# A change to a kernel

A Trainium2 kernel in raw Bass. Each change is traced through the code before it is run; then its result is given, and at the end why.

## The inputs

From the reference program:

~~~python
D_MODEL = 1024
BATCH = 1
SEQ = 256
DEPTH = 2
DEC_BATCH = 8
DEC_SEQ = 1
PAST_LEN = 2048
PAGE_SIZE = 128
N_META = 16
NH_M = 4
DH_M = 128
W_M = NH_M * DH_M
MLSTM_CHUNK = 128
C_CONV = 512
CONV_W = 31
H_A = 8
KV_A = 2
DH_A = 64
ROT_DIM = DH_A // 4
ROPE_THETA = 500000.0
WINDOW = 128
ATTN_BLOCK = WINDOW
D_FF = 2816
FFN_CONV_W = 3
IN_SIZES = (W_M, W_M, W_M, NH_M, NH_M, W_M, C_CONV, C_CONV, H_A * DH_A, KV_A * DH_A, KV_A * DH_A, 3 * D_MODEL)
IN_COLS = sum(IN_SIZES)
RMS_EPS = 1e-6
LN_EPS = 1e-5
kernel_name = "hybrid_mlstm_conformer_swa_step"
_drawn_inputs = setup_inputs
def setup_inputs(seed: int = 0) -> dict:
    key = jax.random.key(seed)
    ks = list(jax.random.split(key, 40))
    def nrm(shape, scale):
        return scale * jax.random.normal(ks.pop(), shape, jnp.float32)
    wb = min(WINDOW, PAST_LEN)
    d = {}
    d['x_prompt'] = nrm((BATCH, SEQ, D_MODEL), 1.0)
    d['x_sample'] = nrm((DEC_BATCH, DEC_SEQ, D_MODEL), 1.0)
    d['state_mlstm_c'] = nrm((DEPTH, DEC_BATCH, NH_M, DH_M, DH_M), 0.05)
    d['state_mlstm_n'] = nrm((DEPTH, DEC_BATCH, NH_M, DH_M), 0.1)
    d['state_mlstm_m'] = nrm((DEPTH, DEC_BATCH, NH_M), 1.0)
    d['state_conv'] = nrm((DEPTH, DEC_BATCH, CONV_W - 1, C_CONV), 0.5)
    d['cache_swa_k'] = nrm((DEPTH, DEC_BATCH, wb, KV_A, DH_A), 1.0)
    d['cache_swa_v'] = nrm((DEPTH, DEC_BATCH, wb, KV_A, DH_A), 1.0)
    d['state_ffn_conv'] = nrm((DEPTH, DEC_BATCH, FFN_CONV_W - 1, D_FF), 1.0)
    d['meta_tokens'] = nrm((N_META, D_MODEL), 1.0)
    d['norm1_g'] = 1.0 + nrm((DEPTH, D_MODEL), 0.02)
    d['w_in'] = nrm((DEPTH, D_MODEL, IN_COLS), D_MODEL ** -0.5)
    d['b_igate'] = nrm((DEPTH, NH_M), 0.1)
    d['b_fgate'] = 3.0 + nrm((DEPTH, NH_M), 0.5)
    d['w_mlstm_out'] = nrm((DEPTH, W_M, D_MODEL), W_M ** -0.5)
    d['w_dconv'] = nrm((DEPTH, CONV_W, C_CONV), CONV_W ** -0.5)
    d['b_dconv'] = nrm((DEPTH, C_CONV), 0.02)
    d['ln_conv_g'] = 1.0 + nrm((DEPTH, C_CONV), 0.02)
    d['ln_conv_b'] = nrm((DEPTH, C_CONV), 0.02)
    d['w_conv_out'] = nrm((DEPTH, C_CONV, D_MODEL), C_CONV ** -0.5)
    d['attn_sinks'] = nrm((DEPTH, H_A), 0.5)
    d['w_attn_out'] = nrm((DEPTH, H_A * DH_A, D_MODEL), (H_A * DH_A) ** -0.5)
    d['b_merge'] = nrm((DEPTH, 3 * D_MODEL), 0.02)
    d['w_out'] = nrm((DEPTH, D_MODEL, D_MODEL), D_MODEL ** -0.5)
    d['norm2_g'] = 1.0 + nrm((DEPTH, D_MODEL), 0.02)
    d['w_ffn_gate'] = nrm((DEPTH, D_MODEL, D_FF), D_MODEL ** -0.5)
    d['w_ffn_up'] = nrm((DEPTH, D_MODEL, D_FF), D_MODEL ** -0.5)
    d['w_ffn_conv'] = nrm((DEPTH, FFN_CONV_W, D_FF), FFN_CONV_W ** -0.5)
    d['b_ffn_conv'] = nrm((DEPTH, D_FF), 0.02)
    d['w_ffn_down'] = nrm((DEPTH, D_FF, D_MODEL), D_FF ** -0.5)
    d['final_norm_g'] = 1.0 + nrm((D_MODEL,), 0.02)
    return d
def setup_inputs(seed=0):
    import zlib
    import numpy as np
    out = dict(_drawn_inputs(seed))
    spreads = {}
    factors = {'attn_sinks': 5.553, 'b_merge': 3.838, 'final_norm_g': 2.797}
    for name, (base, spread) in spreads.items():
        noise = np.random.default_rng([zlib.crc32(name.encode()), seed]).standard_normal(out[name].shape)
        drawn = base * np.exp(spread * noise) if base else spread * noise
        out[name] = __import__('jax').numpy.asarray(drawn.astype(out[name].dtype))
    for name, factor in factors.items():
        out[name] = (out[name] * factor).astype(out[name].dtype)
    return out
~~~

## The kernel

This version passes the check below. Parts that the changes do not touch are left out, as marked.

~~~python
from contextlib import ExitStack
import numpy as np
import concourse.bass as bass
from concourse import mybir
F32 = mybir.dt.float32
F32R = mybir.dt.float32r
ALU = mybir.AluOpType
ACT = mybir.ActivationFunctionType
AX = mybir.AxisListType
P = 128
D_MODEL = 1024
SEQ = 256
DEPTH = 2
NS = 8
PAST_LEN = 2048
N_META = 16
NH_M = 4
# ... lines 18 to 33 left out
NP = N_META + SEQ
T = NP + NS
KD = D_MODEL // P
KC = C_CONV // P
KF = D_FF // P
BLOCKS = [(0, 128), (128, 128), (256, 16)]
# ... lines 40 to 45 left out
GLU_B = GLU_A + C_CONV
Q_A = GLU_B + C_CONV
# ... lines 48 to 54 stand in the diff
for _name, _w in CONST_WIDTHS:
    CONST_AT[_name] = (_at, _at + _w)
# ... lines 57 to 70 left out
def constants():
    c = np.zeros((P, CONST_COLS), np.float32)
    def part(name):
        a, b = CONST_AT[name]
        return c[:, a:b]
# ... lines 76 to 81 left out
    part("cos")[:] = 1.0
    for head in range(2):
        base = head * DH_A
        part("cos")[base:base + half] = np.cos(ang)
        part("cos")[base + half:base + ROT_DIM] = np.cos(ang)
        part("sin")[base:base + half] = -np.sin(ang)
        part("sin")[base + half:base + ROT_DIM] = np.sin(ang)
        for i in range(half):
            part("rot")[base + i, base + half + i] = 1.0
            part("rot")[base + half + i, base + i] = 1.0
    q = np.arange(P)[:, None]
    k = np.arange(P)[None, :]
    part("amask")[:, :P] = np.where(k >= q, 0.0, -MASKED)
# ... lines 95 to 101 stand in the diff
        g, jb = divmod(r, R_A * NS)
        part("half")[r, g * DH_A:(g + 1) * DH_A] = 1.0
        part("eye32")[r, jb] = 1.0
    for b in range(NS):
        part("eye32")[2 * R_A * NS + b, b] = 1.0
# ... lines 107 to 157 left out
RAW_THROUGH = []
for _n in range(N_PIECES):
# ... lines 160 to 165 stand in the diff
TAPS_AT = [BUSY.get(n, 4) if CONV_FROM <= n < CONV_TO else 0 for n in range(N_PIECES)]
assert sum(TAPS_AT) >= KC * CONV_W
# ... lines 168 to 192 left out
Y_BLOCKS = [(N_META, P), (N_META + P, P), (NP, NS)]
def program(nc, ins, outs):
# ... lines 195 to 198 left out
    with ExitStack() as ctx:
        def sb(name, shape, dt=F32):
            return ctx.enter_context(nc.sbuf_tensor(name, shape, dt))
        w_at = (nc.sbuf_base + 31) // 32 * 32
        w_raw = [sb(f"w_raw{i}", [P, 1024]) for i in range(SLOTS)]
        w_lo = [nc.alloc_sbuf_tensor_at(f"w_lo{i}", [P, 1024], F32R, offset=w_at + 4096 * i) for i in range(SLOTS)]
        w_hi = [sb(f"w_hi{i}", [P, 1024], F32R) for i in range(SLOTS)]
        x = sb("x", [P, KD, T])
# ... lines 207 to 218 stand in the diff
        sb("arena", [P, arena_floats])
        def at(name, shape, offset_floats, dt=F32):
            size = int(np.prod(shape[1:]))
            assert offset_floats + size <= arena_floats, (name, offset_floats, size)
            zone[name] = (offset_floats, offset_floats + size)
            return nc.alloc_sbuf_tensor_at(name, shape, dt, offset=arena_at + 4 * offset_floats)
        TK = KC * T
# ... lines 226 to 232 left out
        conv_lo = at("conv_lo", [P, KC, T], o + TK, F32R)
        sig_b = at("sig_b", [P, KC, T], o)
        conv_total = at("conv_total", [P, 2, T], o)
        conv_sq = at("conv_sq", [P, KC, T], o + TK)
        o += 2 * TK
        merged = at("merged", [P, KD, T], o)
        x_squares = at("x_squares", [P, KD, T], o)
        u_pad = at("u_pad", [P, KC, HIST + NP], o)
# ... lines 241 to 246 stand in the diff
        ffn_end = o
        act_hi = at("act_hi", [P, KF, T], 0, F32R)
# ... lines 249 to 252 left out
        qa_t = at("qa_t", [P, R_A, T], o); o += TK
# ... lines 254 to 256 left out
        att_hi = at("att_hi", [P, R_A, T], o, F32R); o += TK
        cache_v_rows = at("cache_v_rows", [P, NS, P], o); o += NS * P
        key_t = at("key_t", [P, NS, P], o)
        att_lo = at("att_lo", [P, R_A, T], o, F32R); o += TK
# ... lines 261 to 275 left out
        kv_rows = at("kv_rows", [P, 4 * P], zone["probs_t"][0])
        o = zone["va_rows"][0]
# ... lines 278 to 285 left out
        conv_raw = at("conv_raw", [120, NS, P], o); o += TK
        qm_t = at("qm_t", [P, NH_M, T], o); o += TK
        vm_t = at("vm_t", [P, NH_M, T], o)
        num_all = at("num_all", [P, NH_M, T], o); o += TK
        o_sig = at("o_sig", [P, NH_M, T], o); o += TK
# ... lines 291 to 297 stand in the diff
        a_row = at("a_row", [4, NP], o + T + NP)
        wt_row = at("wt_row", [4, NP], o + T + 2 * NP); o += TK
# ... lines 300 to 306 left out
        assert o <= zone["cache_k_rows"][0]
        n_rows = at("n_rows", [36, P], zone["km_rows"][0])
        conv_std = at("conv_std", [P, 2, T], zone["km_rows"][0] + P)
        o = zone["o_sig"][0]
# ... lines 311 to 331 left out
        work = [ctx.enter_context(nc.psum_tensor(f"work{i}", [P, 512], F32)) for i in range(5)]
        tile_banks = ps_tile + work[2:5]
        def con(name, rows=P):
            a, b = CONST_AT[name]
            return const[0:rows, a:b]
# ... lines 337 to 340 left out
        def sem(name, per_layer, before=0):
            s = ctx.enter_context(nc.semaphore(name))
            counts[name] = (per_layer, before)
            return s
        def value(name, l, k):
            per_layer, before = counts[name]
            return l * per_layer + before + k
# ... lines 348 to 354 left out
        conv_in = sem("conv_in", 16)
        keys_in = sem("keys_in", 16)
# ... lines 357 to 362 stand in the diff
        stored = sem("stored", 16 * STORES)
        y_stored = sem("y_stored", 0, 64)
# ... lines 365 to 382 left out
        dw_spread = sem("dw_spread", 1)
# ... lines 384 to 400 left out
        hist_ready = sem("hist_ready", 3)
        keys_ready = sem("keys_ready", 2)
# ... lines 403 to 408 stand in the diff
        unit_exp = sem("unit_exp", 30)
        pt_ready = sem("pt_ready", PT_THROUGH[-1])
# ... lines 411 to 418 left out
        masks_ready = sem("masks_ready", 0)
# ... lines 420 to 439 left out
        tap_done = sem("tap_done", KC * CONV_W)
        hist_sum = sem("hist_sum", 5)
# ... lines 442 to 447 stand in the diff
        s_out = sem("s_out", 2)
        s_lo = sem("s_lo", 1)
# ... lines 450 to 480 left out
        ident, ones = con("ident"), con("ones")
        def units_of(u):
            blk, pair = UNITS[u]
            q0, nq = BLOCKS[blk]
            k0 = max(0, q0 - WINDOW)
            nk = q0 + nq - k0
            return blk, pair, q0, nq, k0, nk
# ... lines 488 to 494 stand in the diff
            whole = slot[:, 0:nk * ncol].rearrange("p (k n) -> p k n", k=nk)
            if kind in W_COLS:
# ... lines 497 to 511 left out
            if kind == "down":
                rows = w_ffn_down[l, k0 * P:(k0 + nk) * P, i * ncol:(i + 1) * ncol]
# ... lines 514 to 517 left out
        def _(sp):
# ... lines 519 to 524 left out
            for l in range(DEPTH):
# ... lines 526 to 528 left out
                def load_vectors():
# ... lines 530 to 544 left out
                    sp.dma_start(ffn_raw[:, 0:2, :], hist[0:2 * P].rearrange("(i p) c -> p i c", p=P)).then_inc(ffn_in, 16)
                    sp.dma_start(ffn_raw[0:NS * 2 * KF - 2 * P, 2, :], hist[2 * P:NS * 2 * KF]).then_inc(ffn_in, 16)
                def load_states():
# ... lines 548 to 551 left out
                    with nc.allow_non_contiguous_dma(reason="a few words"):
# ... lines 553 to 555 left out
                        sp.dma_start(sink_b, attn_sinks[l].rearrange("(a h) -> a h", a=1).to_broadcast([P, H_A])).then_inc(tiny_in, 16)
                        sp.dma_start(sink_s, attn_sinks[l].rearrange("(h a c) -> h a c", a=1, c=1)
                                     .to_broadcast([H_A, NS, 1])).then_inc(tiny_in, 16)
# ... lines 559 to 580 left out
                def store_kv():
                    sp.wait_ge(kv_ready, value("kv_ready", l, 1))
                    sp.dma_start(p_k[l, 0].rearrange("t g d -> t (g d)"), kv_rows[:, 0:P]).then_inc(kv_stored, 16)
# ... lines 584 to 589 stand in the diff
                        sp.dma_start(p_m[l].rearrange("a h -> h a"), m_row[:, NP - 1:NP]).then_inc(stored, 16)
                        sp.dma_start(s_m[l].rearrange("b h -> h b"), m_row[:, NP:T]).then_inc(stored, 16)
# ... lines 592 to 605 left out
                def stores_done():
                    sp.wait_ge(conv_stored, value("conv_stored", l, 32))
                    sp.wait_ge(c_stored[0], value("c_stored0", l, 32))
                    sp.wait_ge(c_stored[1], value("c_stored1", l, 32))
# ... lines 610 to 615 stand in the diff
                         90: [shift_windows], 132: [store_ffn], N_PIECES - 2: [stores_done]}
                for n in range(N_PIECES):
# ... lines 618 to 624 left out
            for half in range(2):
                cols = slice(half * 512, (half + 1) * 512)
# ... lines 627 to 632 left out
        def _(pe):
            mm, turn = nc.tensor.matmul, nc.tensor.transpose
# ... lines 635 to 653 left out
            for l in range(DEPTH):
                def turn_norm():
                    pe.wait_ge(norm_in, value("norm_in", l, 16))
                    mm(work[1][:, 0:KD], vec_raw[0:KD, 0, :], ident[0:KD, 0:KD], start=True, stop=True).then_inc(vec_turned, 1)
# ... lines 658 to 751 left out
                def rotate():
# ... lines 753 to 755 left out
                    for i, bank in enumerate((0, 3, 4, 1, 2)):
# ... lines 757 to 759 left out
                        mm(work[bank][:, 0:T], con("rot"), src, start=True, stop=True).then_inc(rotated, 1)
                def move_f():
                    pe.wait_ge(took_dve, value("took_dve", l, DVE_NO["if", 0] + 1))
                    pe.wait_ge(rope_sin, value("rope_sin", l, 1))
                    mm(work[0][0:64, 0:T], con("sel_f", 8), if_rows[:, :], start=True, stop=True).then_inc(f_moved, 1)
                def turn_kv():
# ... lines 766 to 770 left out
                    turn(work[3][0:NS, 3 * P:4 * P], va_t[:, NP:T], ident).then_inc(kv_turned, 1)
# ... lines 772 to 785 left out
                def turn_sample_scores():
                    pe.wait_ge(s_keys_ready, value("s_keys_ready", l, 1))
                    mm(work[2][0:64, 0:P], s_keys[:, :], ident, start=True, stop=True).then_inc(s_turned, 1)
                def turn_sample_probs():
                    pe.wait_ge(s_self, value("s_self", l, 1))
                    mm(work[1][:, P:P + 64], s_rows[:, 0:P], ident[0:64, 0:64], start=True, stop=True)
                    mm(work[1][:, P + 64:P + 96], con("half", 64), p_self[:, :], start=True, stop=True).then_inc(s_turned, 1)
# ... lines 793 to 801 left out
                def score_unit(u):
                    blk, pair, q0, nq, k0, nk = units_of(u)
                    if u == 0:
                        pe.wait_ge(s_out, value("s_out", l, 2))
                        pe.wait_ge(row_step, value("row_step", l, 1))
# ... lines 807 to 812 left out
                def turn_probs(u):
                    blk, pair, q0, nq, k0, nk = units_of(u)
# ... lines 815 to 827 left out
                def values_unit(u):
                    blk, pair, q0, nq, k0, nk = units_of(u)
# ... lines 830 to 832 left out
                    elif pair == 0:
                        pe.wait_ge(att_lo_ready, value("att_lo_ready", l, blk))
# ... lines 835 to 842 left out
                def turn_ml(i):
                    t0, n = BLOCKS[i]
# ... lines 845 to 853 left out
                    for h in range(NH_M):
                        turn(work[bk][0:n, h * P:(h + 1) * P], km_t[:, h, t0:t0 + n], ident)
                    for h in range(NH_M):
                        m = turn(work[bv][0:n, h * P:(h + 1) * P], vm_t[:, h, t0:t0 + n], ident)
                    m.then_inc(ml_turned, 1)
                def turn_a_wt():
                    pe.wait_ge(dw_ready, value("dw_ready", l, 2))
                    pe.wait_ge(att_lo_ready, value("att_lo_ready", l, 3))
                    for i, (t0, n) in enumerate(BLOCKS):
# ... lines 863 to 872 stand in the diff
                    pe.wait_ge(ml_rows_ready, value("ml_rows_ready", l, 2))
                    pe.wait_ge(v_padded, value("v_padded", l, 1))
                    for h in range(NH_M):
                        turn(work[2][0:STACK, h * P:(h + 1) * P], dk_pad[:, h, :, :].rearrange("p r b -> p (r b)")[:, 0:STACK], ident)
                    for h in range(NH_M):
                        m = turn(work[3][0:STACK, h * P:(h + 1) * P], v_pad[:, h, :, :].rearrange("p r b -> p (r b)")[:, 0:STACK], ident)
                    m.then_inc(sk_turned, 1)
                def outer(i):
# ... lines 881 to 886 left out
                    mm(work[3][:, 0:512], dk_stack[:, h * P:(h + 1) * P],
                       vd[:, 4 * half:4 * half + 4, :].rearrange("p b v -> p (b v)"), start=True, stop=True).then_inc(outer_done, 1)
                def nums_sample(h):
# ... lines 890 to 892 left out
                    for b in range(NS):
                        m = mm(work[4][:, T + h * NS + b:T + h * NS + b + 1], c_head[h % 2][:, b, :], qm_t[:, h, NP + b:NP + b + 1],
                               start=True, stop=True)
                    m.then_inc(nums_done, 1)
                def score_ml(h):
                    if h == 0:
                        pe.wait_ge(km_rows_ready, value("km_rows_ready", l, 3))
# ... lines 900 to 911 stand in the diff
                def nums_prompt(h):
                    pe.wait_ge(ml_p_ready, value("ml_p_ready", l, 2 * h + 2))
# ... lines 914 to 920 left out
                    v = [vm_rows[0:ns, blk, h, 0:P] for blk, ns, _, _, _ in SOURCES]
                    v_one = [vm_rows[0:ns, blk, h, :] for blk, ns, _, _, _ in SOURCES]
                    k = [km_rows[0:ns, blk, h * P:(h + 1) * P] for blk, ns, _, _, _ in SOURCES]
                    for blk, ns, t0, nt, c in SOURCES:
                        mm(work[2][:, t0:NP], v[blk], decay_d[0:ns, c:c + nt], start=(blk == 0), stop=(blk == 2))
                    for blk, ns, t0, nt, c in SOURCES:
                        m = mm(work[2][:, NP:NP + P + 1], k[blk], v_one[blk], start=(blk == 0), stop=(blk == 2),
                               skip_group_check=True)
                    m.then_inc(num_done, 1)
                    rows = slice(32 * h, 32 * h + 32)
# ... lines 931 to 934 left out
                def sum_conv():
                    pe.wait_ge(ml_p_ready, value("ml_p_ready", l, 8))
                    pe.wait_ge(conv_added, value("conv_added", l, 3))
                    mm(work[0][:, 0:T], ones[:, 0:P], conv_total[:, 0, :], start=True, stop=True).then_inc(ln_summed, 1)
                def sum_conv_squares():
                    pe.wait_ge(conv_added, value("conv_added", l, 6))
                    pe.wait_ge(dots_inv, value("dots_inv", l, 1))
                    mm(work[1][:, 0:T], ones[:, 0:P], conv_total[:, 1, :], start=True, stop=True).then_inc(ln_summed, 1)
                def spread_m():
                    pe.wait_ge(ml_p_ready, value("ml_p_ready", l, 8))
                    pe.wait_ge(dw_ready, value("dw_ready", l, 3))
                    mm(work[1][:, 0:T], con("sel32", 4), if_rows[0:4, :], start=True, stop=True).then_inc(m_spread, 1)
                def turn_n():
                    pe.wait_ge(n_kept, value("n_kept", l, 4))
                    pe.wait_ge(c_new, value("c_new", l, 8))
                    mm(work[3][0:36, 0:P], n_all, ident, start=True, stop=True).then_inc(n_turned, 1)
# ... lines 951 to 1029 left out
            for j in range(6):
                half, i = divmod(j, 3)
                t0, n = Y_BLOCKS[i]
# ... lines 1033 to 1046 left out
        def _(act):
            go = nc.scalar.activation
            def root_mean(w_sum, n, eps, src, dst, signal):
                act.wait_ge(*w_sum)
                go(dst, src, ACT.Sqrt, bias=eps, scale=1.0 / n).then_inc(signal, 1)
# ... lines 1052 to 1055 left out
            go(mask_r[:, 0:P], ident, ACT.Copy).then_inc(masks_ready, 1)
# ... lines 1057 to 1060 left out
            for l in range(DEPTH):
                def split_hi(n):
                    act.wait_ge(raw_in[n % SLOTS], value(f"raw_in{n % SLOTS}", l, RAW_THROUGH[n]))
                    r, h, _ = split_views(n, 0, PIECES[n][2])
                    go(h, r, ACT.Copy).then_inc(w_hi_ready, 1)
                def first_norm():
                    root_mean((squares_summed, value("squares_summed", l, 0)), D_MODEL, RMS_EPS, work[0][:, 0:T], rms[:, :], rms_ready)
                    act.wait_ge(vec_turned, value("vec_turned", l, 1))
                    go(vec[:, 0:KD], work[1][:, 0:KD], ACT.Copy).then_inc(vec_ready, 1)
                    split_hi(2)
                    for c in range(KD):
                        act.wait_ge(h_ready, value("h_ready", l, c + 1))
                        go(h_hi[:, c, :], h_full[:, c, :], ACT.Copy).then_inc(h_hi_ready, 1)
                def second_norm_hi(c):
                    f = first_token(l, "out")
                    act.wait_ge(took_dve, value("took_dve", l, DVE_NO["out", c] + 1))
                    go(xg_hi[:, c, f:T], x[:, c, f:T], ACT.Copy, scale=vcol("norm2", c)).then_inc(h_hi_ready, 1)
                def take(tile):
                    kind, t = tile
                    f = first_token(l, kind)
                    if kind == "gate":
# ... lines 1082 to 1084 left out
                        go(last_gates[:, :, t], gate_raw[:, t % 2, T - 10:T], ACT.Copy).then_inc(last_gate_kept, 1)
                        go(gate_buf[:, t % 4, f:T], gate_raw[:, t % 2, f:T], ACT.Identity, bias=vcol("b_ffn", t),
                           scale=vcol("w_ffn", 2 * KF + t)).then_inc(gate_first, 1)
# ... lines 1088 to 1111 left out
                def take_vectors():
                    act.wait_ge(vec_turned, value("vec_turned", l, 2))
                    go(vec[:, KD:VEC_COLS], work[1][:, KD:VEC_COLS], ACT.Copy).then_inc(vec_ready, 1)
                    act.wait_ge(vec_turned, value("vec_turned", l, 3))
                    go(ffn_hist[:, :], work[2][:, 0:NS * 2 * KF], ACT.Copy).then_inc(vec_ready, 1)
                def take_history():
                    for half in range(2):
                        act.wait_ge(conv_turned, value("conv_turned", l, half + 1))
                        go(u_hist[:, 4 * half:4 * half + 4, :, :].rearrange("p b t c -> p (b t c)"), work[3 + half][:, 0:480],
                           ACT.Copy).then_inc(hist_ready, 1)
                def take_conv_rows():
                    act.wait_ge(conv_turned, value("conv_turned", l, 3))
                    go(conv_rows[:, :], work[0][0:HIST, :], ACT.Copy)
                    go(conv_rows_s[:, :], work[3][0:NS, :], ACT.Copy).then_inc(hist_ready, 1)
# ... lines 1126 to 1130 left out
                def take_kv():
                    act.wait_ge(kv_turned, value("kv_turned", l, 1))
                    go(kv_rows[:, 0:2 * P], work[3][:, 0:2 * P], ACT.Copy)
                    go(kv_rows[0:NS, 2 * P:4 * P], work[3][0:NS, 2 * P:4 * P], ACT.Copy).then_inc(kv_ready, 1)
                    act.wait_ge(kv_turned, value("kv_turned", l, 2))
                    go(va_rows[:, 0:2, :].rearrange("p i d -> p (i d)"), work[4][:, 0:2 * P], ACT.Copy)
                    go(va_rows[0:N_META, 2, :], work[4][0:N_META, 2 * P:3 * P], ACT.Copy).then_inc(kv_ready, 1)
                def log_forget():
# ... lines 1139 to 1141 left out
                    go(lf_row[:, :], lf_row[:, :], ACT.Exp, scale=-1.0).then_inc(log_step, 1)
# ... lines 1143 to 1145 left out
                def weights_ml():
                    act.wait_ge(row_step, value("row_step", l, 10))
# ... lines 1148 to 1153 stand in the diff
                    go(s_keys[:, 32:64], work[2][:, P:P + 32], ACT.Copy).then_inc(s_keys_ready, 1)
                def exp_sample():
# ... lines 1156 to 1159 left out
                def take_sample_probs():
                    act.wait_ge(s_turned, value("s_turned", l, 2))
                    go(p_keys[:, :], work[1][:, P:P + 64], ACT.Copy).then_inc(s_p_ready, 1)
                def sample_att_hi():
                    act.wait_ge(s_out, value("s_out", l, 2))
                    go(att_hi[:, :, NP:T], att_s[:, :, :], ACT.Copy).then_inc(att_hi_ready, 1)
                def exp_unit(u):
                    blk, pair, q0, nq, k0, nk = units_of(u)
# ... lines 1168 to 1175 left out
                def take_probs(u):
                    blk, pair, q0, nq, k0, nk = units_of(u)
# ... lines 1178 to 1182 left out
                    for i, (c, n) in enumerate(key_chunks(nk)):
                        go(probs_t[0:n, u % 2, i * 512:i * 512 + R_A * nq], work[2 + i][0:n, 0:R_A * nq], ACT.Copy).then_inc(pt_ready, 1)
                def block_att_hi(blk):
                    q0, nq = BLOCKS[blk]
                    act.wait_ge(pv_done, value("pv_done", l, 4 * blk + 4))
# ... lines 1188 to 1194 left out
                def take_sample_ml():
                    act.wait_ge(sk_turned, value("sk_turned", l, 1))
                    go(dk_stack[:, :], work[2][0:STACK, :], ACT.Copy).then_inc(sk_rows_ready, 1)
                    go(v_stack[:, :], work[3][0:STACK, :], ACT.Copy).then_inc(sk_rows_ready, 1)
# ... lines 1199 to 1206 left out
                def take_nums(h):
                    act.wait_ge(num_done, value("num_done", l, h + 1))
                    go(num_all[:, h, 0:NP], work[2][:, 0:NP], ACT.Copy).then_inc(num_ready, 1)
                    go(c_prompt[:, h, :], work[2][:, NP:NP + P], ACT.Copy).then_inc(c_prompt_ready, 1)
                    go(n_all[:, 32 + h:33 + h], work[2][:, NP + P:NP + P + 1], ACT.Copy).then_inc(n_kept, 1)
# ... lines 1212 to 1214 left out
                def silu_conv():
# ... lines 1216 to 1218 left out
                    for c in range(KC):
                        act.wait_ge(conv_silu, value("conv_silu", l, c + 1))
                        go(conv_hi[:, c, :], uc[:, c, :], ACT.Copy).then_inc(conv_hi_ready, 1)
                def sample_nums():
                    act.wait_ge(nums_done, value("nums_done", l, 4))
                    go(num_all[:, :, NP:T], work[4][:, T:T + 32].rearrange("p (h b) -> p h b", h=NH_M), ACT.Copy).then_inc(num_ready, 1)
# ... lines 1225 to 1228 left out
                def take_n():
                    act.wait_ge(n_turned, value("n_turned", l, 1))
                    go(n_rows[:, :], work[3][0:36, 0:P], ACT.Copy).then_inc(n_ready, 1)
                def ml_his():
                    for h in range(NH_M):
                        act.wait_ge(hm_ready, value("hm_ready", l, h + 1))
                        go(ml_hi[:, h, :], num_all[:, h, :], ACT.Copy).then_inc(ml_hi_ready, 1)
                def merged_his(n):
                    for kind, t in PIECES[n][4]:
                        act.wait_ge(merged_ready, value("merged_ready", l, KD + t + 1))
                        f = first_token(l, kind)
                        go(h_hi[:, t, f:T], merged[:, t, f:T], ACT.Copy).then_inc(merged_hi_ready, 1)
# ... lines 1241 to 1245 left out
                def act_his(n):
                    for kind, t in PIECES[n][4]:
                        f = first_token(l, kind)
                        act.wait_ge(took_dve, value("took_dve", l, DVE_NO["up", t] + 1))
                        go(act_hi[:, t, f:T], gate_buf[:, t % 4, f:T], ACT.Copy).then_inc(act_hi_ready, 1)
                def take_gate_rows():
                    act.wait_ge(gates_turned, value("gates_turned", l, 1))
                    go(gate_rows[:, :, :].rearrange("p i c -> p (i c)"), work[1][0:110, 0:2 * P], ACT.Copy).then_inc(gate_rows_ready, 1)
# ... lines 1254 to 1258 left out
                for n in range(N_PIECES):
# ... lines 1260 to 1279 left out
                        take_conv_rows()
                    if n == 10:
# ... lines 1282 to 1288 stand in the diff
                        take_kv()
                    if n == 18:
# ... lines 1291 to 1297 left out
                        exp_unit(SCORES_AT.index(n - 1))
                    if n in TURN_AT:
# ... lines 1300 to 1305 stand in the diff
                    if n == 42:
                        take_ml_rows(2)
# ... lines 1308 to 1353 left out
        def _(pool):
# ... lines 1355 to 1360 left out
            for l in range(DEPTH):
# ... lines 1362 to 1374 left out
                def rope_cosine():
                    pool.wait_ge(tables_in, 16)
                    for i in range(5):
                        q = qa_t[:, i, :] if i < R_A else ka_t[:, :]
                        pool.wait_ge(rotated, value("rotated", l, i + 1))
                        tt(q, q, con("cos"), ALU.mult).then_inc(rope_cos, 1)
                def scale_c(h):
# ... lines 1382 to 1384 left out
                    tt(c, c, dw_b[:, h, NS:2 * NS].unsqueeze(2).to_broadcast([P, NS, P]), ALU.mult).then_inc(c_scaled, 1)
                def spread_v(h):
# ... lines 1387 to 1390 left out
                    tt(vd[:, :, :], v_stack[:, h * P:(h + 1) * P].bitcast(F32).unsqueeze(1).to_broadcast([STACK, NS, P]),
                       con("eye32", STACK)[:, 0:NS].unsqueeze(2).to_broadcast([STACK, NS, P]), ALU.mult).then_inc(vd_ready, 1)
                def pad_samples():
# ... lines 1394 to 1397 left out
                    tt(v_pad[:, :, :, 0:NS], vm_t[:, :, NP:T].unsqueeze(2).to_broadcast([P, NH_M, 3, NS]),
                       ones[:, 0:96].rearrange("p (h r b) -> p h r b", h=NH_M, r=3), ALU.mult).then_inc(v_padded, 1)
# ... lines 1400 to 1424 left out
        def _(dve):
# ... lines 1426 to 1445 left out
            for l in range(DEPTH):
                def split_lo(n):
                    dve.wait_ge(w_hi_ready, value("w_hi_ready", l, n + 1))
                    r, h, lo = split_views(n, 0, PIECES[n][2])
                    tt(lo, r, h.bitcast(F32), ALU.subtract).then_inc(w_split[n % SLOTS], 1)
                def first_norm():
# ... lines 1452 to 1455 left out
                    def lo(c):
                        dve.wait_ge(h_hi_ready, value("h_hi_ready", l, c + 1))
                        tt(h_lo[:, c, :], h_full[:, c, :], h_hi[:, c, :].bitcast(F32), ALU.subtract).then_inc(h_lo_ready, 1)
# ... lines 1459 to 1463 left out
                def second_norm_lo(c):
# ... lines 1465 to 1469 left out
                    stt(xg_lo[:, c, f:T], x[:, c, f:T], vcol("norm2", c), xg_hi[:, c, f:T].bitcast(F32), ALU.mult, ALU.subtract).then_inc(h_lo_ready, 1)
# ... lines 1471 to 1544 left out
                def conv_sample():
# ... lines 1546 to 1548 left out
                    tt(flat, flat, vcol("w_dconv", 0, 120).unsqueeze(1).to_broadcast([P, NS, 120]), ALU.mult).then_inc(hist_sum, 1)
# ... lines 1550 to 1559 left out
                    tt(dst, dst, vcol("b_dconv", 0, 4).unsqueeze(2).to_broadcast([P, KC, NS]), ALU.add).then_inc(hist_sum, 1)
                def rope():
                    dve.wait_ge(tables_in, 16)
                    for i, bank in enumerate((0, 3, 4, 1, 2)):
# ... lines 1564 to 1568 left out
                        tt(tmp, work[bank][:, 0:T], con("sin"), ALU.mult).then_inc(rope_sin, 1)
# ... lines 1570 to 1576 left out
                def row_stage():
                    steps = [0]
                    def step(ins, wait=True):
                        steps[0] += 1
                        ins.then_inc(row_step, 1)
                        if wait:
                            dve.wait_ge(row_step, value("row_step", l, steps[0]))
# ... lines 1584 to 1595 left out
                    step(tt(d, ig[:, NP:T], m_row[:, NP:T], ALU.subtract), wait=False)
# ... lines 1597 to 1610 left out
                def softmax_sample_2():
# ... lines 1612 to 1619 left out
                    ts(p_self[:, :], con("eye32", 64), s_rows[:, P:P + 1], None, ALU.mult).then_inc(s_self, 1)
                def output_sample():
                    dve.wait_ge(s_pv_done, value("s_pv_done", l, 1))
                    tt(att_s[:, :, :], work[1][:, P + 64:P + 96].rearrange("p (j b) -> p j b", j=R_A),
                       va_t[:, NP:T].unsqueeze(1).to_broadcast([P, R_A, NS]), ALU.mult).then_inc(s_out, 1)
# ... lines 1625 to 1627 left out
                def sample_att_lo():
                    dve.wait_ge(att_hi_ready, value("att_hi_ready", l, 1))
                    tt(att_lo[:, :, NP:T], att_s[:, :, :], att_hi[:, :, NP:T].bitcast(F32), ALU.subtract).then_inc(s_lo, 1)
                def softmax_unit_1(u):
                    blk, pair, q0, nq, k0, nk = units_of(u)
# ... lines 1633 to 1640 left out
                    for g in range(KV_A):
                        stt(scores[0:nq, u % 2, 2 * g * nk:2 * (g + 1) * nk].rearrange("p (j k) -> p j k", j=2),
                            work[g][0:nq, 0:2 * nk].rearrange("p (j k) -> p j k", j=2), DH_A ** -0.5,
                            mask.unsqueeze(1).to_broadcast([nq, 2, nk]), ALU.mult, ALU.add).then_inc(masked, 1)
# ... lines 1645 to 1653 left out
                    tt(rest, sink, top, ALU.subtract).then_inc(unit_max, 1)
                def softmax_unit_2(u):
                    blk, pair, q0, nq, k0, nk = units_of(u)
# ... lines 1657 to 1663 left out
                    tt(s, s, sm[0:nq, 8:12].unsqueeze(2).to_broadcast([nq, R_A, nk]), ALU.mult).then_inc(unit_p, 1)
                def block_att_lo(blk):
                    q0, nq = BLOCKS[blk]
# ... lines 1667 to 1672 stand in the diff
                    dve.tensor_copy(small[0:N_META, 72:80], work[4][0:N_META, 16:24]).then_inc(a_wt_ready, 1)
                def km_weighted(i):
# ... lines 1675 to 1677 left out
                    tt(km_rows[0:n, i, :].rearrange("p (h d) -> p h d", h=NH_M),
                       work[(0, 2, 0)[i]][0:n, :].rearrange("p (h d) -> p h d", h=NH_M),
                       a_wt[0:n, i, 4:8].unsqueeze(2).to_broadcast([n, NH_M, P]), ALU.mult).then_inc(km_rows_ready, 1)
                def sample_dk():
# ... lines 1682 to 1684 left out
                    tt(dk_pad[:, :, :, 0:NS], km_t[:, :, NP:T].unsqueeze(2).to_broadcast([P, NH_M, 3, NS]),
                       dw_b[:, :, 0:NS].unsqueeze(2).to_broadcast([P, NH_M, 3, NS]), ALU.mult).then_inc(dk_ready, 1)
# ... lines 1687 to 1693 left out
                def sample_lows():
                    for k, (stack, bank, rows) in enumerate(((dk_stack, 2, slice(64, 72)), (v_stack, 3, slice(32, 40)))):
                        dve.wait_ge(sk_rows_ready, value("sk_rows_ready", l, k + 1))
                        tt(stack[rows, :], work[bank][rows, :], stack[rows, :].bitcast(F32), ALU.subtract).then_inc(sk_lo_ready, 1)
# ... lines 1698 to 1719 left out
                def conv_los():
                    for c in range(KC):
                        dve.wait_ge(conv_hi_ready, value("conv_hi_ready", l, c + 1))
                        tt(conv_lo[:, c, :], uc[:, c, :], conv_hi[:, c, :].bitcast(F32), ALU.subtract).then_inc(conv_lo_ready, 1)
# ... lines 1724 to 1729 left out
                def divide_nums():
# ... lines 1731 to 1735 left out
                    for h in range(NH_M):
                        dve.wait_ge(ml_hi_ready, value("ml_hi_ready", l, h + 1))
                        tt(ml_lo[:, h, :], num_all[:, h, :], ml_hi[:, h, :].bitcast(F32), ALU.subtract).then_inc(ml_lo_ready, 1)
                def merged_los(n):
                    for kind, t in PIECES[n][4]:
                        dve.wait_ge(merged_hi_ready, value("merged_hi_ready", l, t + 1))
                        f = first_token(l, kind)
                        tt(h_lo[:, t, f:T], merged[:, t, f:T], h_hi[:, t, f:T].bitcast(F32), ALU.subtract).then_inc(merged_lo_ready, 1)
                def act_los(n):
                    for kind, t in PIECES[n][4]:
                        f = first_token(l, kind)
                        dve.wait_ge(act_hi_ready, value("act_hi_ready", l, t + 1))
                        tt(act_lo[:, t, f:T], gate_buf[:, t % 4, f:T], act_hi[:, t, f:T].bitcast(F32), ALU.subtract).then_inc(act_lo_ready, 1)
# ... lines 1749 to 1753 left out
                for n in range(N_PIECES):
# ... lines 1755 to 1781 left out
                    if n - 1 in VALUES_AT[1::2]:
# ... lines 1783 to 1788 stand in the diff
                        km_weighted(0)
# ... lines 1790 to 1840 left out
~~~

## The check

Each version is built for the chip and then run in the instruction-level simulator with its race detector on. The run must end, and the outputs must be finite and agree with the reference within bounds. A version can fail by a data race, a semaphore race, a deadlock, NaN or inf, wrong values, a read of memory that it has not written, or a refusal by the build. The simulator fills memory that was never written with NaN and refuses most reads of bytes that still belong to an earlier tile.

## Change 1, to the kernel above

~~~diff
--- before.py
+++ after.py
@@ -48,7 +48,7 @@
 K_A = Q_A + H_A * DH_A
 G_PRE = K_A + 2 * KV_A * DH_A
 CONST_WIDTHS = [("ident", P), ("ones", NP), ("rot", P), ("cos", T), ("sin", T), ("amask", 2 * P),
-                ("pmask", P), ("sel", NH_M * P), ("sel32", P), ("sel_f", 64),
+                ("pmask", P), ("sel32", P), ("sel_f", 64),
                 ("half", P), ("eye32", R_A * NS)]
 CONST_AT = {}
 _at = 0
@@ -95,7 +95,6 @@
     part("amask")[:, P:] = np.where(k <= q, 0.0, -MASKED)
     part("pmask")[:] = np.where(q <= k, 0.0, MASKED)
     for h in range(NH_M):
-        part("sel")[h, h * P:(h + 1) * P] = 1.0
         part("sel32")[h, 32 * h:32 * h + 32] = 1.0
         part("sel_f")[NH_M + h, h] = 1.0
     for r in range(2 * R_A * NS):
@@ -160,6 +159,8 @@
     RAW_THROUGH.append((RAW_THROUGH[_n - SLOTS] if _n >= SLOTS else 0) + 16 * DMAS[_n])
 SQ_STEPS = 2 * KD - 2
 GROUPS = [STEP["glub", 0], STEP["out", 0], STEP["gate", 0]]
+SOURCES = [(0, 128, 0, 272, 0), (1, 128, 128, 144, 272), (2, 16, 256, 16, 416)]
+SOURCE_COLS = 432
 UNITS = [(blk, pair) for blk in range(3) for pair in range(2)]
 CONV_FROM, CONV_TO = 8, 51
 BUSY = {10: 2, 14: 0, 15: 0, 16: 3, 17: 1, 18: 1, 19: 0, 20: 1, 39: 0, 40: 3, 41: 1, **{n: 2 for n in range(21, 37, 2)}}
@@ -207,12 +208,15 @@
         h_hi = sb("h_hi", [P, KD, T], F32R)
         h_lo = sb("h_lo", [P, KD, T], F32R)
         const = sb("const", [P, CONST_COLS])
+        raw_at = (nc.sbuf_base + 31) // 32 * 32
         vec_raw = sb("vec_raw", [P, 3, P])
+        ffn_raw = sb("ffn_raw", [P, 3, P])
+        cm_rows = nc.alloc_sbuf_tensor_at("cm_rows", [P, SOURCE_COLS], F32R, offset=raw_at)
         vec = sb("vec", [P, VEC_COLS])
-        ffn_raw = sb("ffn_raw", [P, 3, P])
         ffn_hist = sb("ffn_hist", [P, NS * 2 * KF])
         small = sb("small", [P, 128])
-        mask_r = sb("mask_r", [P, 2 * P], F32R)
+        mask_r = sb("mask_r", [P, P + SOURCE_COLS], F32R)
+        ones_r = sb("ones_r", [P, P], F32R)
         zone = {}
         arena_at = (nc.sbuf_base + 31) // 32 * 32
         arena_floats = 30016
@@ -241,6 +245,7 @@
         u_new = at("u_new", [P, KC, NS], o + KC * (HIST + NP))
         u_hist = at("u_hist", [P, NS, HIST, KC], o + KC * (HIST + NP + NS))
         assert KC * (HIST + NP + NS) + 960 <= KD * T
+        cm_parts = at("cm_parts", [4, 3, NP], zone["u_hist"][0], F32R)
         o += KD * T
         uc = at("uc", [P, KC, T], o)
         o += TK
@@ -291,7 +296,8 @@
         ml_hi = at("ml_hi", [P, NH_M, T], o, F32R)
         if_rows = at("if_rows", [8, T], o)
         m_row = at("m_row", [4, T], o + T)
-        cdw_row = at("cdw_row", [4, NP + 2 * NS], o + 2 * T); o += TK
+        cdw_row = at("cdw_row", [4, NP + 2 * NS], o + 2 * T)
+        dw_diag = at("dw_diag", [4, NH_M, 2 * NS], o + 2 * T + NP + 2 * NS); o += TK
         ml_lo = at("ml_lo", [P, NH_M, T], o, F32R)
         lf_row = at("lf_row", [4, T], o)
         b_row = at("b_row", [4, NP], o + T)
@@ -357,6 +363,7 @@
         values_in = sem("values_in", 16)
         tiny_in = sem("tiny_in", 16 * 5)
         c_in = [sem(f"c_in{i}", 32) for i in range(2)]
+        cm_in = sem("cm_in", 16 * 9)
         shifted = sem("shifted", 64)
         conv_stored = sem("conv_stored", 32)
         kv_stored = sem("kv_stored", 64)
@@ -403,6 +410,7 @@
         kv_ready = sem("kv_ready", 2)
         log_step = sem("log_step", 3)
         dw_ready = sem("dw_ready", 3)
+        cm_hi_ready = sem("cm_hi_ready", 1)
         s_keys_ready = sem("s_keys_ready", 1)
         s_exp = sem("s_exp", 2)
         s_p_ready = sem("s_p_ready", 1)
@@ -442,6 +450,8 @@
         rope_sin = sem("rope_sin", 5)
         roped = sem("roped", 5)
         row_step = sem("row_step", 10)
+        cm_rest = sem("cm_rest", 3)
+        dw_diag_ready = sem("dw_diag_ready", 1)
         qk_ready = sem("qk_ready", 1)
         s_max = sem("s_max", 9)
         s_self = sem("s_self", 1)
@@ -488,7 +498,6 @@
         GROUP_ROWS = [slice(g * DH_A, (g + 1) * DH_A) for g in range(KV_A)]
         def key_chunks(nk):
             return [(0, P)] + ([(P, nk - P)] if nk > P else [])
-        SOURCES = [(0, 128, 0, 272, 0), (1, 128, 128, 144, 272), (2, 16, 256, 16, 416)]
         def weight_source(l, n):
             kind, i, nk, ncol, _, k0 = PIECES[n]
             slot = w_raw[n % SLOTS]
@@ -584,6 +593,12 @@
                     sp.dma_start(p_v[l, 0].rearrange("t g d -> t (g d)"), kv_rows[:, P:2 * P]).then_inc(kv_stored, 16)
                     sp.dma_start(s_k[l, :, WINDOW - 1].rearrange("b g d -> b (g d)"), kv_rows[0:NS, 2 * P:3 * P]).then_inc(kv_stored, 16)
                     sp.dma_start(s_v[l, :, WINDOW - 1].rearrange("b g d -> b (g d)"), kv_rows[0:NS, 3 * P:4 * P]).then_inc(kv_stored, 16)
+                def lay_out_cm():
+                    sp.wait_ge(cm_rest, value("cm_rest", l, 3))
+                    with nc.allow_non_contiguous_dma(reason="a few rows"):
+                        for blk, ns, t0, nt, c in SOURCES:
+                            for part in range(3):
+                                sp.dma_start(cm_rows[part:P:32, c:c + nt].bitcast(F32), cm_parts[:, part, t0:NP].bitcast(F32)).then_inc(cm_in, 16)
                 def store_m():
                     sp.wait_ge(row_step, value("row_step", l, 8))
                     with nc.allow_non_contiguous_dma(reason="a few words"):
@@ -610,6 +625,7 @@
                     sp.wait_ge(kv_stored, value("kv_stored", l, 64))
                     sp.wait_ge(stored, value("stored", l, 16 * STORES))
                 other = {0: [load_norm], 3: [load_vectors], 6: [load_states], 14: [store_conv], 24: [store_kv], 28: [store_m],
+                         45: [lay_out_cm],
                          43: [lambda: load_c(0), lambda: load_c(1)],
                          50: [lambda: store_c(0)], 52: [lambda: load_c(2), lambda: store_c(1)], 54: [lambda: load_c(3)],
                          57: [lambda: store_c(2)], 59: [lambda: store_c(3)], 60: [store_c_prompt], 64: [store_n],
@@ -863,10 +879,9 @@
                         for c, row in ((8 * i, a_row), (8 * i + 4, wt_row)):
                             mm(work[4][0:n, c:c + 4], row[:, t0:t0 + n], ident[0:4, 0:4], start=True, stop=True)
                 def spread_dw():
-                    for h in range(NH_M):
-                        m = mm(work[4][:, 32 + 16 * h:48 + 16 * h], con("sel", 4)[:, h * P:(h + 1) * P], cdw_row[:, NP:NP + 2 * NS],
-                               start=True, stop=True)
-                    m.then_inc(dw_spread, 1)
+                    pe.wait_ge(dw_diag_ready, value("dw_diag_ready", l, 1))
+                    mm(work[4][:, 32:96], ones[0:4, 0:P], dw_diag[:, :, :].rearrange("p h c -> p (h c)"), start=True, stop=True)\
+                        .then_inc(dw_spread, 1)
                 def turn_sample_ml():
                     pe.wait_ge(dk_ready, value("dk_ready", l, 2))
                     pe.wait_ge(km_rows_ready, value("km_rows_ready", l, 2))
@@ -900,12 +915,11 @@
                         pe.wait_ge(ml_rows_ready, value("ml_rows_ready", l, 3))
                     else:
                         pe.wait_ge(ml_p_ready, value("ml_p_ready", l, 2 * h))
-                    pe.wait_ge(masks_ready, 2)
-                    for blk, ns, t0, nt, c in SOURCES:
-                        w = min(nt, P)
-                        mm(work[0][0:ns, c:c + nt], con("sel", 4)[:, h * P:h * P + ns], cdw_row[:, t0:t0 + nt], start=True, stop=False,
-                           skip_group_check=True)
-                        mm(work[0][0:ns, c:c + w], mask_r[:, 0:ns], mask_r[:, P:P + w], start=False, stop=True, skip_group_check=True)
+                    pe.wait_ge(masks_ready, 7)
+                    pe.wait_ge(cm_in, value("cm_in", l, 16 * 9))
+                    three = slice(32 * h, 32 * h + 3)
+                    mm(work[0][:, 0:SOURCE_COLS], ones_r[three, :], cm_rows[three, :], start=True, stop=False)
+                    mm(work[0][:, 0:SOURCE_COLS], mask_r[:, 0:P], mask_r[:, P:P + SOURCE_COLS], start=False, stop=True)
                     for blk, ns, t0, nt, c in SOURCES:
                         m = mm(work[1][0:ns, c:c + nt], km_t[:, h, blk * P:blk * P + ns], qm_t[:, h, t0:t0 + nt], start=True, stop=True)
                     m.then_inc(ml_scored, 1)
@@ -1148,6 +1162,9 @@
                     go(cdw_row[:, NP:NP + 2 * NS], cdw_row[:, NP:NP + 2 * NS], ACT.Exp).then_inc(dw_ready, 1)
                     go(wt_row[:, :], a_row[:, :], ACT.Exp, bias=cm_last).then_inc(dw_ready, 1)
                     go(if_rows[0:4, :], m_row[:, :], ACT.Exp, scale=-1.0).then_inc(dw_ready, 1)
+                def split_cm():
+                    act.wait_ge(row_step, value("row_step", l, 10))
+                    go(cm_parts[:, 0, :], cdw_row[:, 0:NP], ACT.Copy).then_inc(cm_hi_ready, 1)
                 def take_sample_scores():
                     act.wait_ge(s_scored, value("s_scored", l, 1))
                     go(s_keys[:, 0:32], work[1][:, P:P + 32], ACT.Copy)
@@ -1282,7 +1299,12 @@
                         take_keys()
                         if l == 0:
                             act.wait_ge(tables_in, 16)
-                            go(mask_r[:, P:2 * P], con("pmask"), ACT.Copy).then_inc(masks_ready, 1)
+                            go(ones_r[:, :], ones[:, 0:P], ACT.Copy).then_inc(masks_ready, 1)
+                            for blk, ns, t0, nt, c in SOURCES:
+                                w = min(nt, P)
+                                go(mask_r[:, P + c:P + c + w], con("pmask")[:, 0:w], ACT.Copy).then_inc(masks_ready, 1)
+                                if nt > w:
+                                    go(mask_r[:, P + c + w:P + c + nt], ones[:, 0:nt - w], ACT.Copy, scale=0.0).then_inc(masks_ready, 1)
                     if n == 16:
                         log_forget()
                         take_sample_scores()
@@ -1300,6 +1322,8 @@
                         take_probs(TURN_AT.index(n))
                     if n - 1 in VALUES_AT[1::2]:
                         block_att_hi(VALUES_AT.index(n - 1) // 2)
+                    if n == 36:
+                        split_cm()
                     if n == 40:
                         take_ml_rows(0)
                         take_ml_rows(1)
@@ -1667,6 +1691,17 @@
                     dve.wait_ge(att_hi_ready, value("att_hi_ready", l, blk + 2))
                     tt(att_lo[:, :, q0:q0 + nq], work[4][:, 0:R_A * nq].rearrange("p (j q) -> p j q", j=R_A),
                        att_hi[:, :, q0:q0 + nq].bitcast(F32), ALU.subtract).then_inc(att_lo_ready, 1)
+                def split_cm():
+                    dve.wait_ge(cm_hi_ready, value("cm_hi_ready", l, 1))
+                    tt(cm_parts[:, 2, :].bitcast(F32), cdw_row[:, 0:NP], cm_parts[:, 0, :].bitcast(F32), ALU.subtract).then_inc(cm_rest, 1)
+                    dve.wait_ge(cm_rest, value("cm_rest", l, 1))
+                    dve.tensor_copy(cm_parts[:, 1, :], cm_parts[:, 2, :].bitcast(F32)).then_inc(cm_rest, 1)
+                    dve.wait_ge(cm_rest, value("cm_rest", l, 2))
+                    tt(cm_parts[:, 2, :], cm_parts[:, 2, :].bitcast(F32), cm_parts[:, 1, :].bitcast(F32), ALU.subtract).then_inc(cm_rest, 1)
+                def lay_out_dw():
+                    dve.wait_ge(dw_ready, value("dw_ready", l, 1))
+                    tt(dw_diag[:, :, :], cdw_row[:, NP:NP + 2 * NS].unsqueeze(1).to_broadcast([4, NH_M, 2 * NS]),
+                       ident[0:4, 0:4].unsqueeze(2).to_broadcast([4, NH_M, 2 * NS]), ALU.mult).then_inc(dw_diag_ready, 1)
                 def take_a_wt():
                     dve.wait_ge(dw_spread, value("dw_spread", l, 1))
                     dve.tensor_copy(small[:, 56:72], work[4][:, 0:16]).then_inc(a_wt_ready, 1)
@@ -1783,6 +1818,9 @@
                         block_att_lo(VALUES_AT.index(n - 1) // 2)
                     if n in SCORES_AT:
                         softmax_unit_1(SCORES_AT.index(n))
+                    if n == 38:
+                        lay_out_dw()
+                        split_cm()
                     if n == 39:
                         take_a_wt()
                         sample_dk()
~~~

### Trace

1. The hunks in order.
- CONST_WIDTHS drops `("sel", NH_M * P)`, and `constants()` drops its fill; `const` shrinks by 512 columns.
- `SOURCES` moves to module level; `SOURCE_COLS = 432`.
- SBUF: `ffn_raw` moves next to `vec_raw`; `cm_rows` [128, 432] F32R aliases at `raw_at`; `mask_r` grows to 560 columns; `ones_r` [128,128] is new.
- Arena: `cm_parts` [4,3,272] F32R at `u_hist`'s offset; `dw_diag` [4,4,16] after `cdw_row`.
- Semaphores: `cm_in` (144 per layer), `cm_hi_ready` (1), `cm_rest` (3), `dw_diag_ready` (1).
- SP: `lay_out_cm` at piece 45, nine DMAs.
- PE: `spread_dw` becomes one matmul into `work[4][:, 32:96]`; `score_ml` becomes two matmuls into `work[0][:, 0:432]`.
- ACT: `split_cm` at n == 36; masks at layer 0.
- DVE: `split_cm`, `lay_out_dw` at n == 38.

2. Space. `const` loses 512*4 = 2048 bytes per partition. `mask_r` gains (560-256)*4 = 1216, `ones_r` adds 512; total 1728. Net shrink is 320 bytes, plus alignment. Fits.

3. Does `cm_rows` stay inside its bytes? `raw_at` is the base rounded up to 32 before `vec_raw`. `vec_raw` is 384 floats and `ffn_raw` 384 floats: 768 floats, 3072 bytes, adjacent. `cm_rows` needs 1728 bytes: all of `vec_raw` plus 48 columns of `ffn_raw`. If tensors are aligned at 32, `vec_raw` begins at `raw_at`; the same form is used for `w_at`. It does not reach `vec`.

4. Who uses `vec_raw` and `ffn_raw` beside `cm_rows`? In layer l, load_norm at piece 0 and load_vectors at 3 write them; PE turns them early, with `take_vectors` on ACT waiting `vec_turned`. `cm_rows` is written from piece 45. SP waits `cm_rest` 3, which follows DVE n == 38 work, which follows ACT `row_step` 10 work at n == 36. PE reads of raws precede `vec_turned` 3, which ACT waited before take_vectors, and ACT's later `cm_hi_ready` carries that order to DVE and SP, provided take_vectors precedes n == 36 in ACT's order; its call line is left out, but conv_sample's `vcol("w_dconv")` needs it early. In the next layer, load_norm overwrites `vec_raw` while PE's score_ml reads of layer 0 must be finished. `stores_done` at the last piece waits `stored` and c_stored, including c_prompt stores, which follow `num_done` of the heads, which follow score_ml on PE. SP then issues load_norm afterwards. Ordered.

5. Does `cm_rows` hold written bytes everywhere the matmul reads? `cm_rows[part:P:32, c:c+nt]` gives partitions part, part+32, part+64, part+96: four rows, for heads 0..3. `three = slice(32*h, 32*h+3)` reads rows 32h..32h+2. Columns 0..271, 272..415, 416..431 cover 432. Source `cm_parts[:, part, t0:NP]`: widths 272, 144, 16. Shapes [4, nt] match. The partition step of 32 rows on the SBUF side is in dim 0, where the Trainium skill's DMA page places the partition. Nine DMAs times 16 = 144 = `16 * 9`. For l=1 the wait is 288. All nine share one semaphore, but the waiter asks for the complete total, and no other layer is in flight.

6. Operand start partitions for `ones_r[three]` and `cm_rows[three]`: 0, 32, 64, 96 with K = 3. The TensorE page allows row tiles at 0/32/64/96; both operands agree. A K=3 matmul at 96 writes 128 output partitions. Then `mask_r` matmul has K=128. Both write `work[0][:, 0:432]`, 1728 bytes, in one bank. PSUM page: different row tiles may not write one bank at the same time. The pair is row tile at 32h (32 rows) then full array. Is this a different row tile hazard? The existing code has K=4 then K=128 at row 0, still with sizes differing; here the row groups overlap, since the full 128-row matmul includes group 32h. MATMULs start and complete in program order, and an overlapping row group cannot run concurrently with it. The next matmuls write `work[1]`, full-height; no small row tile borders another. Across heads, `work[0]` waits `ml_p_ready`. The page's stated collision is for row tiles of one tiling mode, so it does not reach this pair. `values` matmuls with GROUP_ROWS are untouched.

7. Accumulation: the first with start=True clears the bank x four quadrants and writes all 432 columns on 128 partitions; the second accumulates over the same columns. Does the wide output write partitions the old one did not? Block 2 has ns=16, so rows 16..127 of columns 416..431 now hold finite values; readers take `work[0][0:ns]`. For work[0] the earlier readers are gated by km_rows_ready 3.

8. Is the value right? Old: row h of cdw over t for every output partition, plus `mask_r[:, 0:ns]` (identity) against pmask columns 0:w. New: sum of hi + mid + rest = cdw to fp32 with ones_r = 1; mask columns c..c+w hold pmask, the rest 0. For blk 0: w=128, zeros 144; blk 1: w=128, zeros 16; blk 2: w=16, none. pmask rows 16..127 for blk 2 feed only partitions 16+. `masks_ready` increments: 1 identity, 1 ones_r, 3 pmask, 2 zeros: 7. Wait 7 matches, if no other increments exist; the count before was 2 = identity plus pmask. `sem("masks_ready", 0)`, unscaled. Any other earlier waiter on a smaller number stays satisfiable. `ones[:, 0:144]` lies within NP=272. MASKED rounded to F32R times identity is as before.

9. F32R split precision: hi = cdw rounded on ACT, `cm_parts[:, 2]` is written through a bitcast F32 as the exact residual, mid = rounded copy, rest = residual minus mid written rounded. Waits: `cm_hi_ready` 1, cm_rest 1, cm_rest 2. The last is in place on the same element and shape, fine. DMA bitcasts both sides to F32: no cast, so SP is legal. But does the matmul accept F32R bytes written by a DMA as F32? If the build asks that F32R operands come from rounding producers, the DMA into `cm_rows` names F32 on the alias's view. The bytes copied are already rounded. The kernel has other cases: the split's F32R writers are all engines. The Trainium skill only says float32r destination always casts and that a float32r source is read as float32; a bitcast to F32 on both avoids the cast. No page gives a rounding-producer check, so it stays a small residue.

10. `cm_parts` in `u_hist`: `u_hist` starts at o + KC*(30+272+8) = o+1240, length 960; `cm_parts` takes 3*272 = 816 floats. Does it collide? u_hist readers: conv_sample on DVE (hist_sum). `merged` and `x_squares` share the zone: `merged` is KD*T=2240 floats at the same base; 1240+816 = 2056, so inside. `merged` writes come after the mixers ("out" kinds late). conv_sample is DVE work; ACT's hi write to cm_parts must follow it. ACT split_cm waits `row_step` 10, and row_stage on DVE may precede or follow conv_sample. conv_sample is history, tied to hist_ready near n=10, and BUSY frees pieces 14, 15 for such work. Its call line is left out, but by n=36 ACT has run exp_units waiting on DVE's masked softmax units, in DVE program order; conv_sample at an earlier piece is covered. In the last lines `flat` is multiplied in u_hist and reduced, done before. cm_parts readers (DMAs) complete before `cm_in` 144, waited by PE before scores, and `merged` follows.

11. `u_pad` taps run in pieces 8..50 and read only `u_pad` columns, o..o+1208; `u_new` is at 1208..1240. No overlap with cm_parts.

12. `dw_diag` at o+2T+NP+16 = o+560+272+16 = o+848, 64 floats, to 912; TK = 1120. Inside `ml_hi`'s zone; ml_hi is written after divide. Does anything else in that zone overlap? `if_rows` o..280, m_row to 560, cdw_row to 848. Printed lines show none. Written on DVE with DW after `dw_ready` 1: ACT's exp of the dw columns increments it. PE waits dw_diag_ready; the removed wait on cdw_row is through DVE. `turn_a_wt` precedes with dw_ready 2 and att_lo_ready.

13. `spread_dw` value: sum over 4 partitions of diag: column 16h+c gets cdw[h, c] broadcast on 128 partitions. `[:, 32:96]` matches 4*16 = 64. `ident[0:4,0:4]` broadcast legal on DVE: three-dimensional views. work[4] also holds turn_a_wt's groups just before: start=True clears bits for bank, but all those groups are single matmuls. Correct.

14. Deadlock. DVE at n == 38: lay_out_dw needs dw_ready 1 and split_cm needs cm_hi_ready from ACT at n == 36. ACT reaches n=36 without DVE 38, unless work at ACT ≤36 needs DVE >38; block_att waits concern earlier pieces. PE's spread_dw comes around 38–39: take_a_wt at DVE 39 waits `dw_spread` after lay_out_dw. PE's spread_dw waits DVE's n=38 item, whose predecessors need PE's earlier pieces. If PE calls it at its n=38, weight-split for that piece was done before. The call line is left out. SP at 45 waits cm_rest 3 from DVE 38; SP's piece-45 load runs ahead of PE by SLOTS. Weight loads ahead: SP waits slot release before DVE gets data; DVE at 38 needs only pieces ≤42, loaded by SP before 45. PE scores wait cm_in after ml_rows_ready 3, ACT n=42 or later; SP piece 45 loads need slot freed by pieces 45-SLOTS, computed by PE before. If SLOTS were small, PE at score piece about 43 would need SP at 45 to pass a wait on piece 45-SLOTS ≤ 42: satisfiable provided SP runs `other` before or soon after that piece's load. load_c at 43 and store_c at 50 show the same stagger: heads' c. Where score_ml(0) sits is left out.

15. Dictionary `other`: key 45 before 43 in text is harmless, distinct. Is 45 elsewhere? Not in the printed part.

16. Leftover uses of `con("sel", 4)`: both printed removed. Other mask_r use: the old [P:P+w]. `ones_r` and mask reads by PE wait 7. The value `cm_in` uses per-layer 144: 0 and 144 bases. cdw_row reader ACT split and ACT exp of `NP:` columns disjoint; next-layer rewrite of cdw_row by DVE follows DVE's own reads.

17. No fault is established. The riskiest new access is the alias of `cm_rows` over `vec_raw`/`ffn_raw`, closed by `sp.wait_ge(cm_rest, value("cm_rest", l, 3))` for the write and by stores_done before the reload. Residual risk: the position of score_ml(0) against SP's piece 45, and conv_sample's position. The forecast is a pass.

Verdict before the run: it passes the check (chance of passing: 77 in 100).

### Result

The version passed the check. It also gave the right result on a Trainium2 chip.

## Why change 1 passed

A near version read memory that it had not written, or went out of bounds:

~~~text
RuntimeError: Attempt to read data for sbuf tensor cm_parts_72 (id: 53) accessed memory that's potentially conflicting with
  - cm_parts_r_73 (line 229, 
~~~

From that version to this one:

~~~diff
--- before.py
+++ after.py
@@ -212,6 +212,5 @@
         vec_raw = sb("vec_raw", [P, 3, P])
         ffn_raw = sb("ffn_raw", [P, 3, P])
-        cm_rows = nc.alloc_sbuf_tensor_at("cm_rows", [P, SOURCE_COLS], F32, offset=raw_at)
-        cm_rows_r = nc.alloc_sbuf_tensor_at("cm_rows_r", [P, SOURCE_COLS], F32R, offset=raw_at)
+        cm_rows = nc.alloc_sbuf_tensor_at("cm_rows", [P, SOURCE_COLS], F32R, offset=raw_at)
         vec = sb("vec", [P, VEC_COLS])
         ffn_hist = sb("ffn_hist", [P, NS * 2 * KF])
@@ -247,6 +246,5 @@
         u_hist = at("u_hist", [P, NS, HIST, KC], o + KC * (HIST + NP + NS))
         assert KC * (HIST + NP + NS) + 960 <= KD * T
-        cm_parts = at("cm_parts", [4, 3, NP], zone["u_hist"][0])
-        cm_parts_r = at("cm_parts_r", [4, 3, NP], zone["u_hist"][0], F32R)
+        cm_parts = at("cm_parts", [4, 3, NP], zone["u_hist"][0], F32R)
         o += KD * T
         uc = at("uc", [P, KC, T], o)
@@ -601,5 +599,5 @@
                         for blk, ns, t0, nt, c in SOURCES:
                             for part in range(3):
-                                sp.dma_start(cm_rows[part:P:32, c:c + nt], cm_parts[:, part, t0:NP]).then_inc(cm_in, 16)
+                                sp.dma_start(cm_rows[part:P:32, c:c + nt].bitcast(F32), cm_parts[:, part, t0:NP].bitcast(F32)).then_inc(cm_in, 16)
                 def store_m():
                     sp.wait_ge(row_step, value("row_step", l, 8))
@@ -921,5 +919,5 @@
                     pe.wait_ge(cm_in, value("cm_in", l, 16 * 9))
                     three = slice(32 * h, 32 * h + 3)
-                    mm(work[0][:, 0:SOURCE_COLS], ones_r[three, :], cm_rows_r[three, :], start=True, stop=False)
+                    mm(work[0][:, 0:SOURCE_COLS], ones_r[three, :], cm_rows[three, :], start=True, stop=False)
                     mm(work[0][:, 0:SOURCE_COLS], mask_r[:, 0:P], mask_r[:, P:P + SOURCE_COLS], start=False, stop=True)
                     for blk, ns, t0, nt, c in SOURCES:
@@ -1167,5 +1165,5 @@
                 def split_cm():
                     act.wait_ge(row_step, value("row_step", l, 10))
-                    go(cm_parts_r[:, 0, :], cdw_row[:, 0:NP], ACT.Copy).then_inc(cm_hi_ready, 1)
+                    go(cm_parts[:, 0, :], cdw_row[:, 0:NP], ACT.Copy).then_inc(cm_hi_ready, 1)
                 def take_sample_scores():
                     act.wait_ge(s_scored, value("s_scored", l, 1))
@@ -1696,9 +1694,9 @@
                 def split_cm():
                     dve.wait_ge(cm_hi_ready, value("cm_hi_ready", l, 1))
-                    tt(cm_parts[:, 2, :], cdw_row[:, 0:NP], cm_parts_r[:, 0, :].bitcast(F32), ALU.subtract).then_inc(cm_rest, 1)
+                    tt(cm_parts[:, 2, :].bitcast(F32), cdw_row[:, 0:NP], cm_parts[:, 0, :].bitcast(F32), ALU.subtract).then_inc(cm_rest, 1)
                     dve.wait_ge(cm_rest, value("cm_rest", l, 1))
-                    dve.tensor_copy(cm_parts_r[:, 1, :], cm_parts[:, 2, :]).then_inc(cm_rest, 1)
+                    dve.tensor_copy(cm_parts[:, 1, :], cm_parts[:, 2, :].bitcast(F32)).then_inc(cm_rest, 1)
                     dve.wait_ge(cm_rest, value("cm_rest", l, 2))
-                    tt(cm_parts_r[:, 2, :], cm_parts[:, 2, :], cm_parts_r[:, 1, :].bitcast(F32), ALU.subtract).then_inc(cm_rest, 1)
+                    tt(cm_parts[:, 2, :], cm_parts[:, 2, :].bitcast(F32), cm_parts[:, 1, :].bitcast(F32), ALU.subtract).then_inc(cm_rest, 1)
                 def lay_out_dw():
                     dve.wait_ge(dw_ready, value("dw_ready", l, 1))
~~~

The change most easily breaks where full-precision and rounded data share bytes. The DVE writes the residual as F32 into plane 2 of `cm_parts`, planes 0 and 1 hold rounded values, SP copies all three planes as plain F32, and PE reads them as F32R. The new version allocates one F32R tensor and changes dtype by view: `cm_parts = at("cm_parts", [4, 3, NP], zone["u_hist"][0], F32R)`, read through `cm_parts[:, part, t0:NP].bitcast(F32)`. Writer and reader therefore use one name.

The near version had two allocations at one offset, `cm_parts` and `cm_parts_r`. Its message reports a read of `cm_parts` that potentially conflicts with `cm_parts_r`. The likely read is SP's copy of plane 0, which ACT wrote as `cm_parts_r[:, 0, :]`; the message does not name the instruction. `cm_rows` and `cm_rows_r` repeat the pattern (DMA writes one, the matmul reads the other); whether that would also be refused is not run.

The message, which is cut short here, implies the rule: the simulator refuses most reads under one tensor name of bytes last written under another. The overlay of `cm_rows` over `vec_raw` passes: SP writes `cm_rows` and PE reads it under that same name. Order comes from `cm_hi_ready`, `cm_rest` and `cm_in`. The chip run also gave the right result.

The trace in hindsight. The forecast was right. Step 9 met the deciding lines, the bitcasts on one tensor, but asked only about dtype and rounding, not about names; step 17 ranked the `vec_raw` overlay riskiest instead.

Step 12 is false at "the removed wait on cdw_row": the old `spread_dw` held no wait, and the diff's only removed wait is `pe.wait_ge(masks_ready, 2)`. Step 4 is false at "`stores_done` at the last piece": its key is `N_PIECES - 2`, the last piece but one; the order before the next layer's `load_norm` still holds.

Steps 4, 6, 10 and 14 rest partly on left-out lines: the calls of the vector turns, the rest of `nums_prompt`, the calls of `conv_sample`, and the places of `spread_dw` and `score_ml`. The pass settles step 9's doubt about a DMA filling F32R bytes for this build, and shows that step 14's waits do not deadlock.

To carry over. When a change lays F32 and F32R data over the same bytes, check that each read uses the tensor name that last wrote those bytes; one allocation with `.bitcast` views satisfied the simulator here, two allocations at one offset did not.
